# A change to a kernel

A Trainium2 kernel in Tile. Each change is traced through the code before it is run; then its result is given, and at the end why.

## The inputs

From the reference program:

~~~python
D_MODEL = 1024
BATCH = 1
SEQ = 512
DEPTH = 1
CHUNK = 128
A_GROUPS = 8
A_WIDTH = 1024
A_GROUP_DIM = A_WIDTH // A_GROUPS
N_HEADS = 8
N_KV_HEADS = 2
HEAD_DIM = 128
IDX_HEADS = 8
IDX_DIM = 64
TOPK_MAX = 256
Q_BLOCK = 128
ROPE_THETA = 500000.0
ROT_DIM = HEAD_DIM // 4
IDX_ROT_DIM = IDX_DIM // 4
D_FF = -(-8 * D_MODEL // (3 * 256)) * 256
EPS = 1e-6
NEG_INF = -1e30
IN_SIZES = (A_WIDTH, A_WIDTH, N_HEADS * HEAD_DIM, N_KV_HEADS * HEAD_DIM,
            N_KV_HEADS * HEAD_DIM, IDX_HEADS * IDX_DIM, IDX_DIM, IDX_HEADS,
            D_MODEL, D_MODEL)
IN_COLS = sum(IN_SIZES)
kernel_name = "hybrid_gated_gmlp_dsa_block"
_drawn_inputs = setup_inputs
def setup_inputs(seed: int = 0) -> dict:
    key = jax.random.key(seed)
    ks = jax.random.split(key, 24)
    f32 = jnp.float32
    nrm = lambda k_, shape, scale: jax.random.normal(k_, shape, f32) * scale
    d = D_MODEL
    x = jax.random.normal(ks[0], (BATCH, SEQ, d), f32)
    c = jax.random.normal(ks[1], (BATCH, d), f32)
    offset = jax.random.randint(ks[2], (BATCH, 1), 0, 1024, dtype=jnp.int32)
    positions = offset + jnp.arange(SEQ, dtype=jnp.int32)[None, :]
    return {
        "x": x,
        "c": c,
        "positions": positions,
        "w_ada": nrm(ks[3], (DEPTH, d, 6 * d), 0.5 * d ** -0.5),
        "b_ada": nrm(ks[4], (DEPTH, 6 * d), 0.02),
        "norm1_g": 1.0 + nrm(ks[5], (DEPTH, d), 0.02),
        "w_in": nrm(ks[6], (DEPTH, d, IN_COLS), d ** -0.5),
        "gmlp_ln_g": 1.0 + nrm(ks[7], (DEPTH, A_WIDTH), 0.02),
        "gmlp_ln_b": nrm(ks[8], (DEPTH, A_WIDTH), 0.02),
        "gmlp_w_s": nrm(ks[9], (DEPTH, A_GROUPS, CHUNK, CHUNK), 0.5 * CHUNK ** -0.5),
        "gmlp_b_s": 1.0 + nrm(ks[10], (DEPTH, A_GROUPS, CHUNK), 0.02),
        "idx_k_ln_g": 1.0 + nrm(ks[11], (DEPTH, IDX_DIM), 0.02),
        "idx_k_ln_b": nrm(ks[12], (DEPTH, IDX_DIM), 0.02),
        "w_proj_a": nrm(ks[13], (DEPTH, A_WIDTH, d), A_WIDTH ** -0.5),
        "w_proj_b": nrm(ks[14], (DEPTH, N_HEADS * HEAD_DIM, d), (N_HEADS * HEAD_DIM) ** -0.5),
        "w_out": nrm(ks[15], (DEPTH, d, d), d ** -0.5),
        "norm2_g": 1.0 + nrm(ks[16], (DEPTH, d), 0.02),
        "w_ffn_in": nrm(ks[17], (DEPTH, d, 2 * D_FF), d ** -0.5),
        "w_ffn_out": nrm(ks[18], (DEPTH, D_FF, d), D_FF ** -0.5),
        "final_norm_g": 1.0 + nrm(ks[19], (d,), 0.02),
    }
def setup_inputs(seed=0):
    import zlib
    import numpy as np
    out = dict(_drawn_inputs(seed))
    spreads = {}
    factors = {'b_ada': 2.858,
     'norm1_g': 8.0,
     'gmlp_ln_g': 8.0,
     'gmlp_ln_b': 8.0,
     'gmlp_b_s': 8.0,
     'idx_k_ln_g': 8.0,
     'idx_k_ln_b': 8.0,
     'norm2_g': 8.0,
     'final_norm_g': 2.837}
    for name, (base, spread) in spreads.items():
        noise = np.random.default_rng([zlib.crc32(name.encode()), seed]).standard_normal(out[name].shape)
        drawn = base * np.exp(spread * noise) if base else spread * noise
        out[name] = __import__('jax').numpy.asarray(drawn.astype(out[name].dtype))
    for name, factor in factors.items():
        out[name] = (out[name] * factor).astype(out[name].dtype)
    return out
~~~

## The kernel

This version passes the check below. Parts that the changes do not touch are left out, as marked.

~~~python
import math
from collections import deque
from contextlib import ExitStack
import concourse.bass as bass
import concourse.tile as tile
from concourse import mybir
from concourse._compat import with_exitstack
F32 = mybir.dt.float32
F32R = mybir.dt.float32r
I32 = mybir.dt.int32
AF = mybir.ActivationFunctionType
OP = mybir.AluOpType
AX = mybir.AxisListType
S = 512
D = 1024
DFF = 2816
EPS = 1e-6
# ... lines 18 to 23 left out
def block_kernel(ctx: ExitStack, tc: tile.TileContext, x, positions, w_ada, b_ada, w_in,
                 gmlp_ln_g, gmlp_ln_b, gmlp_w_s, gmlp_b_s, w_proj_a, w_proj_b,
                 w_out, w_ffn_in, w_ffn_out, final_norm_g, small, consts, out):
    nc = tc.nc
    T, V, A, P, SY = nc.tensor, nc.vector, nc.scalar, nc.gpsimd, nc.sync
    ctx.enter_context(tc.manual_schedule())
    base = ctx.enter_context(tc.tile_pool(name="base", bufs=1))
    psum = ctx.enter_context(tc.tile_pool(name="psum", bufs=1, space=bass.MemoryType.PSUM))
    x, out = x[0], out[0]
    w_ada, w_in, w_ffn_in, w_ffn_out = w_ada[0], w_in[0], w_ffn_in[0], w_ffn_out[0]
    w_pa, w_pb, w_o = w_proj_a[0], w_proj_b[0], w_out[0]
    def bank(k, name="bank"):
        return psum.tile([128, 512], F32, name=name, tag=f"b{k}", bufs=1)
# ... lines 37 to 45 left out
    stream, wseq, chunk = [], [], {}
# ... lines 47 to 49 left out
    def add_w(src, kts, c0, n, lo=None, where=None):
        stream.append(dict(kind="w", src=src, kts=kts, c0=c0, n=n, lo=lo or V, where=where))
        wseq.append(len(stream) - 1)
        return len(stream) - 1
    def add_m(dma, fn, early=False, mid=True):
        stream.append(dict(kind="m", fn=fn, dma=dma, early=early, mid=mid and not early))
        return len(stream) - 1
    def issue(i):
        e = stream[i]
# ... lines 59 to 62 left out
        elif e["kind"] == "m" and e["mid"]:
            raw = mid.tile([128, 1024], F32, name="mraw", tag="A2", bufs=1)
        else:
            raw = base.tile([128, 1024], F32, name="raw", tag="raw", bufs=RAWB)
# ... lines 67 to 70 left out
        k0, nk, n = e["kts"][0], len(e["kts"]), e["n"]
        src = e["src"][k0 * 128:(k0 + nk) * 128, :]
# ... lines 73 to 75 left out
        for c0, cn in (e["c0"] if isinstance(e["c0"], tuple) else ((e["c0"], n),)):
            SY.dma_start(v[:, :, o:o + cn], src[:, c0:c0 + cn].rearrange("(j p) n -> p j n", p=128))
            o += cn
    def prep(i):
        e = stream[i]
# ... lines 81 to 83 left out
        m = len(e["kts"]) * e["n"]
        if e["where"] is None:
            hi = base.tile([128, 1024], F32R, name="hi", tag="hi", bufs=3)
            lo = base.tile([128, 1024], F32R, name="lo", tag="lo", bufs=3)
        else:
            t = ffn[0].tile([128, 2, 1024], F32R, name="wx", tag=e["where"], bufs=1)
            hi, lo = t[:, 0], t[:, 1]
        A.activation(hi[:, :m], e["raw"][:, :m], AF.Copy)
        if e["lo"] == "later":
            e["do"] = lambda: V.tensor_sub(lo[:, :m], e["raw"][:, :m], f(hi[:, :m]))
        else:
            e["lo"].tensor_sub(lo[:, :m], e["raw"][:, :m], f(hi[:, :m]))
        chunk[i] = (e["view"](hi), e["view"](lo))
    def ensure(upto):
        upto = min(upto, len(stream) - 1, st["limit"] - 1)
        while True:
            for i in range(st["prep"], min(st["prep"] + 16, len(stream), st["limit"])):
                if "raw" in stream[i]:
                    continue
                if room(i):
                    issue(i)
                elif stream[i]["kind"] == "w" or not stream[i]["mid"]:
# ... lines 106 to 110 left out
    def room(i):
        e = stream[i]
        pend = stream[st["prep"]:i]
# ... lines 114 to 118 left out
    def get(i, ahead=2):
        k = wseq.index(i)
        ensure(wseq[min(k + ahead, len(wseq) - 1)])
        return chunk[i]
# ... lines 123 to 133 left out
    mid = mid_stack.enter_context(tc.tile_pool(name="mid", bufs=1))
    ffn = []
    def s2pair(k, dt=F32R, name="s2"):
        return base.tile([128, 2, S], dt, name=f"{name}{k}", tag=f"S2_{k}", bufs=1)
    wa = w_ada.rearrange("(p j) n -> p j n", j=8)
    accw = mid.tile([128, 2, 2, 256], F32, name="accw", tag="P0", bufs=1)
    UNITS = ((0, 1), (1, 1), (2, 2), (4, 2), (6, 2))
    def mac(o, w, j, first):
        if first:
            V.tensor_scalar(o, w, cs[:, j:j + 1], None, op0=OP.mult)
        else:
            V.scalar_tensor_tensor(o, w, cs[:, j:j + 1], o, op0=OP.mult, op1=OP.add)
    def mod_w(u):
        k0, nk = UNITS[u]
        n = 128 * nk
        nj = 4 // nk
        for j0 in range(0, 8, nj):
            def dma(raw, j0=j0):
                v = raw.rearrange("p (j s n) -> p j s n", j=nj, s=2)
                for s in range(2):
                    SY.dma_start(v[:, :, s, :], wa[:, j0:j0 + nj, s * D + k0 * 128:s * D + k0 * 128 + n])
# ... lines 155 to 159 left out
    acc = {}
    def mod_sec(sec):
        for half in range(2):
            for q in range(4):
                def dma(raw, half=half, q=q):
                    v = raw.rearrange("p (j n) -> p j n", j=2)
                    SY.dma_start(v, wa[:, 2 * q:2 * q + 2, sec * D + half * 512:sec * D + (half + 1) * 512])
                def fn(raw, half=half, q=q):
                    if q == 0:
                        acc[sec, half] = base.tile([128, 512], F32, name="acc", tag="acc", bufs=2)
                    v = raw.rearrange("p (j n) -> p j n", j=2)
                    for j in range(2):
                        mac(acc[sec, half], v[:, j], 2 * q + j, q == 0 and j == 0)
                    if q == 3:
                        ah = None
                        if sec == 5:
                            return
                        if sec == 2:
                            ah = t512("ah", F32R)
                            al = base.tile([128, 512], F32R, name="al", tag="acc", bufs=2)
                            V.tensor_copy(ah, acc[sec, half])
                            V.tensor_sub(al, acc[sec, half], f(ah))
                            acc[sec, half] = al
                        sec_done.append((sec, half, tick[0] + 1, ah))
                yield dma, fn
    def group(src, c0, n=256, K=8, mods=None, pool=False, where=None, nm=1, mraw=True):
        ids = []
        for k0 in range(0, K, 4):
            ids.append(add_w(src, list(range(k0, min(K, k0 + 4))), c0, n,
                             P if pool == 2 or pool and k0 % 8 == 0 else V, where.pop(0) if where else None))
            for _ in range(nm):
                m = next(mods, None) if mods is not None else None
                if m is not None:
                    add_m(*m, mid=mods is mm_ and mraw)
        return ids
    W1M, W1 = [], []
    mods1 = [mod_w(u) for u in range(len(UNITS))]
    for c in "00w11w2222w33w33w44w44ww":
        if c == "w":
            W1.append(add_w(w_in, [len(W1)], ((3072, 256), (3584, 512)), 768, "later"))
        else:
            W1M.append(add_m(*next(mods1[int(c)]), True))
    W_Q = [group(w_in, 2048 + 256 * g) for g in range(2)]
    W_VKI = [add_w(w_in, kts, ((3328, 256), (4096, 72)), 328) for kts in ([0, 1, 2], [3, 4, 5], [6, 7])]
    W_Q += [group(w_in, 2048 + 256 * g) for g in range(2, 4)]
    def mods_mid():
        for sec in (2, 3, 4):
            yield from mod_sec(sec)
    mm_ = mods_mid()
    W_AV = [group(w_in, 1024 + 256 * g, pool=True) for g in range(4)]
    W_AU = [group(w_in, 256 * g, pool=2) for g in range(4)]
    W_GA, W_PA = [], []
    for g in range(4):
        W_GA.append(group(w_in, 4168 + 256 * g, mods=mm_, pool=2))
        W_PA.append(group(w_pa, 256 * g, mods=mm_, pool=2))
# ... lines 215 to 223 stand in the diff
        wh = ["E5", "E6", "E0", "E1"] if g == 0 else None
# ... lines 225 to 231 stand in the diff
    xt = []
    for i in range(4):
        t = base.tile([128, D], F32, name=f"x{i}", tag=f"X{i}", bufs=1)
        SY.dma_start(t, x[i * 128:(i + 1) * 128, :])
        xt.append(t)
        if i == 0:
            SY.dma_start(cst[:, 0:128], consts[:, 0:128])
        if i in (0, 2):
            issue(W1M[i // 2])
    posi = mid.tile([128, 128], I32, name="posi", tag="A0", bufs=1)
    P.dma_start(posi, positions)
    sm = base.tile([128, 64], F32, name="sm")
    mhalf = base.tile([128, 8], F32, name="mhalf")
    ones = mid.tile([128, 128], F32, name="ones", tag="A3", bufs=1)
    onesr = base.tile([128, 128], F32R, name="onesr")
    P.memset(mhalf, -0.5)
    P.memset(ones, 1.0)
    V.tensor_copy(onesr, ones)
    def t512(name, dt=F32):
        return base.tile([128, 512], dt, name=name, tag="t512", bufs=3)
    def rstd(dst, src, n, scale):
        P.tensor_scalar(dst, src, scale, EPS, op0=OP.mult, op1=OP.add)
        P.tensor_tensor(dst, dst, mhalf[:, :n], op=OP.pow)
    def split(hi, lo, src):
        A.activation(hi, src, AF.Copy)
        V.tensor_sub(lo, src, f(hi))
# ... lines 258 to 260 left out
    ch = chain.append
    ch(lambda: V.tensor_copy(posf, posi))
    ch(lambda: V.tensor_scalar(ang, posf, freq, None, op0=OP.mult))
    ch(lambda: V.tensor_scalar(nl, ang, float(1.0 / (2 * math.pi)), MAGIC, op0=OP.mult, op1=OP.add))
    ch(lambda: V.tensor_scalar(nl, nl, -MAGIC, None, op0=OP.add))
    ch(lambda: V.tensor_scalar(nh, nl, MAGIC * 2048.0, None, op0=OP.add))
    ch(lambda: V.tensor_scalar(nh, nh, -MAGIC * 2048.0, None, op0=OP.add))
    ch(lambda: V.tensor_sub(nl, nl, nh))
    for pi, which in ((0, nh), (0, nl), (1, nh), (1, nl), (2, nh), (2, nl), (3, nh)):
        ch(lambda pi=pi, which=which: V.scalar_tensor_tensor(ang, which, -TWO_PI[pi], ang, op0=OP.mult, op1=OP.add))
    for cmp, sgn in ((OP.is_gt, -1.0), (OP.is_lt, 1.0)):
        ch(lambda cmp=cmp, sgn=sgn: V.tensor_scalar(t0, ang, -sgn * math.pi, sgn * 2 * math.pi, op0=cmp, op1=OP.mult))
        ch(lambda: V.tensor_add(ang, ang, t0))
    ch(lambda: V.tensor_scalar(ang, ang, 3.1415925, -3.1415925, op0=OP.min, op1=OP.max))
    ch(lambda: V.scalar_tensor_tensor(nl, ang, -1.0, ang, op0=OP.mult, op1=OP.max))
    ch(lambda: V.tensor_scalar(nl, nl, -1.0, math.pi / 2, op0=OP.mult, op1=OP.add))
# ... lines 277 to 279 left out
    P.memset(tab["i"][:, 0], 1.0)
    P.memset(tab["i"][:, 1], 0.0)
    def sines():
        A.activation(sn[:, 0:3:2], nl[:, None, :].to_broadcast([128, 2, 128]), AF.Sin)
        A.activation(sn[:, 1], ang, AF.Sin, scale=-1.0)
        A.activation(sn[:, 3], ang, AF.Sin)
    def table_dma(b):
        o = slice(b * 128, (b + 1) * 128)
        for h in range(2):
            SY.dma_start(tab["q"][h * 16:(h + 1) * 16, :, o], sn[b * 32:b * 32 + 16, 2 * h:2 * h + 2, :])
            for q in range(2):
                SY.dma_start(tab["i"][q * 64 + h * 8:q * 64 + h * 8 + 8, :, o],
                            sn[b * 32:b * 32 + 16:2, 2 * h:2 * h + 2, :])
    def run_chain(n):
        for _ in range(n):
            if chain:
                chain.pop(0)()
    junk = mid.tile([128, D], F32, name="junk", tag="P1", bufs=1)
    ss1 = sm[:, 0:4]
    for b_ in (bsc1, bsc2):
# ... lines 300 to 308 stand in the diff
            sec_done.pop(0)
            a = acc[sec, half]
            p = bank(mbank[0], "mod")
            if sec in (2, 5):
                T.matmul(p, onesr, ah, start=True, stop=False)
                T.matmul(p, onesr, a, start=False, stop=True)
                d = gate_b[1 if sec == 2 else 2][:, half * 512:(half + 1) * 512]
                V.tensor_add(d, d, p)
                continue
            for k in range(4):
                T.transpose(p[:, k * 128:(k + 1) * 128], a[:, k * 128:(k + 1) * 128], ident)
            o = slice(half * 4, half * 4 + 4)
            if sec == 3:
                d = Gc[:, 1, 8 + half * 4:12 + half * 4]
                V.tensor_reduce(d, p.rearrange("p (k n) -> p k n", k=4), op=OP.add, axis=AX.X)
                V.tensor_add(d, d, bsh2[:, o])
            else:
                d = Gc[:, 1, half * 4:half * 4 + 4]
                V.tensor_reduce(d, p.rearrange("p (k n) -> p k n", k=4), op=OP.add, axis=AX.X)
                V.tensor_add(d, d, bsc2[:, o])
                V.tensor_mul(d, d, n2c[:, o])
    mbank = [7]
# ... lines 331 to 334 left out
    def unit_of(kt):
        return next((u for u, (k0, _) in enumerate(UNITS) if k0 == kt), None)
    def stage_M(kt):
        u = unit_of(kt)
        if u is None:
            return None
        nk = UNITS[u][1]
        pm = bank(7, "modS")
# ... lines 343 to 347 left out
    def stage_T(kt):
        pt = bank(6, "xT")
        for i in range(4):
            T.transpose(pt[:, i * 128:(i + 1) * 128], xt[i][:, kt * 128:(kt + 1) * 128], ident)
        return pt
    def stage_G(kt, pm):
        if pm is None:
            return
        nk = UNITS[unit_of(kt)][1]
        o = slice(kt, kt + nk)
# ... lines 358 to 360 left out
    def stage_E(kt, pt):
        g, sh = G1[:, 1, kt:kt + 1], G1[:, 0, kt:kt + 1]
        A.activation(hT[kt][0], pt, AF.Identity, scale=g, bias=sh)
        hf = hfs[kt] = t512("hf")
        A.activation(hf, pt, AF.Identity, scale=g, bias=sh)
    warm = bank(0, "warm")
    for _ in range(30):
        T.matmul(warm[:, :128], ident, ident, start=True, stop=True)
    def norm1(i):
        A.activation(junk, xt[i], AF.Square, accum_out=ss1[:, i:i + 1])
        rstd(ss1[:, i:i + 1], ss1[:, i:i + 1], 1, 1.0 / D)
    norm1(0)
    for i in range(4):
# ... lines 374 to 381 left out
        if i < 2:
            A.activation(xt[i], xt[i], AF.Copy, scale=ss1[:, i:i + 1])
        else:
            V.tensor_scalar(xt[i], xt[i], ss1[:, i:i + 1], None, op0=OP.mult)
    ensure(W1[0])
    stream[W1[0]]["do"]()
    stage_E(0, stage_T(0))
    pk = [bank(4, "k0"), bank(5, "k1")]
    pqi = [bank(i, f"qi{i}") for i in range(4)]
# ... lines 391 to 393 left out
    for kt in range(8):
        hi, lo = chunk[W1[kt]]
# ... lines 396 to 399 left out
        wl = [(hi[:, 0, m * 128:(m + 1) * 128], lo[:, 0, m * 128:(m + 1) * 128]) for m in range(6)]
# ... lines 401 to 410 left out
        if kt < 7:
            stage_G(kt + 1, nx[0])
            stage_E(kt + 1, nx[1])
            stream[W1[kt + 1]]["do"]()
# ... lines 415 to 418 left out
        if kt == 0:
            P.dma_start(gate_b[1], rows_bcast(b_ada[0, 2 * D:3 * D], D))
        if kt == 4:
            sines()
            SY.dma_start(cst[:, 128:256], consts[:, 128:256])
        elif kt > 4:
# ... lines 425 to 430 left out
    def rope_a(key, v, kind, m):
        sh = t512("sh")
# ... lines 433 to 444 left out
    for m in range(4):
        A.activation(qif[m // 2][:, m % 2], pqi[m], AF.Copy)
    for e in range(2):
        A.activation(kf[:, e], pk[e], AF.Copy)
    def qi_a(m):
        rope_a(("qi", m), qif[m // 2][:, m % 2], "i", 128)
    def qi_b(m):
# ... lines 452 to 454 left out
        A.activation(e[0:64], v[0:64], AF.Copy)
        A.activation(o[64:128], v[64:128], AF.Copy)
# ... lines 457 to 462 left out
    def k_b(h):
        rope_b(("k", h))
        split(k_hi[:, h], k_lo[:, h], kf[:, h])
# ... lines 466 to 473 left out
    def ki_stats():
        for tk in range(4):
            A.activation(kit[:, tk], pv[tk][:, 256:320], AF.Copy)
        for tk in range(4):
# ... lines 478 to 480 left out
        for tk in range(4):
            A.activation(wi[:, tk], pv[tk][:, 320:328], AF.Copy, scale=8 ** -0.5)
            A.activation(v_hi[:, tk], pv[tk][:, :256], AF.Copy)
    def ki_norm():
        for tk in range(4):
            V.tensor_scalar(kin[:, tk].rearrange("p (a n) -> p a n", a=2),
                            kit[:, tk, None, :].to_broadcast([128, 2, 64]), mv[:, tk, 0:1], rki[:, tk:tk + 1],
                            op0=OP.subtract, op1=OP.mult)
        for tk in range(4):
# ... lines 490 to 494 left out
    def ki_T():
        kp.append(bank(4, "kiT"))
        for tk in range(4):
            T.transpose(kp[0][:, tk * 128:(tk + 1) * 128], kin[:, tk], ident)
    def ki_a():
        p = kp[0]
        kr.append(mid.tile([128, S], F32, name="kr", tag="A1", bufs=1))
        A.activation(kr[0], p, AF.Identity, scale=igc, bias=ibc)
        rope_a("ki", kr[0], "i", 128)
    def ki_b():
        rope_b("ki")
        split(ki_hi, ki_lo, kr[0])
# ... lines 507 to 510 left out
    def idx_mm(u):
        i, h = u
        n = (i + 1) * 128
        p = bank(4 + ibank[0] % 4, "idx")
        ibank[0] += 1
        r = slice(64 * (h % 2), 64 * (h % 2) + 64)
        tt = slice(i * 128, (i + 1) * 128)
# ... lines 518 to 522 left out
    def idx_acc(u):
        i, h = u
        n = (i + 1) * 128
        rl = t512("rl")
        A.activation(rl[:, :n], ip[u][:, :n], AF.Relu, scale=0.125)
        if h == 0:
            P.memset(sco[i], 0.0)
        V.scalar_tensor_tensor(sco[i], rl[:, :n], wi[:, i, h:h + 1], sco[i], op0=OP.mult, op1=OP.add)
        if h == 7:
            causal(i, FILL)
    def causal(i, fill):
        d = sco[i][:, i * 128:(i + 1) * 128]
        P.affine_select(d, d, pattern=[[-1, 128]], compare_op=OP.is_ge, fill=fill, base=0, channel_multiplier=1)
# ... lines 536 to 543 left out
    def topk_end(i):
        V.tensor_scalar(sco[i], sco[i], -3.2e38, NEG, op0=OP.is_gt, op1=OP.mult)
# ... lines 546 to 554 left out
    def opt_b(ids, K, rhs, banks, evac, per_chunk=None, post=None):
        pb = [bank(b, "pb") for b in banks]
        for i in ids:
            if per_chunk:
                per_chunk()
            hi, lo = get(i)
            kts = stream[i]["kts"]
# ... lines 562 to 572 left out
    def opt_a_mm(o, tk, hi, lo, kts, lhs, K, first=True):
        for j, kt in enumerate(kts):
            a = tuple(t[:, tk * 128:(tk + 1) * 128] for t in lhs[kt])
            mm3(o, a, (hi[:, j], lo[:, j]), kt == 0 and first, kt == K - 1, skip_group_check=True)
    def bank2(k, name):
        return bank(k, name).rearrange("p (a n) -> p a n", a=2)
    GB_ = [0]
    def nbanks():
        GB_[0] ^= 1
        return (0, 1) if GB_[0] else (2, 3)
# ... lines 583 to 618 left out
    def vki():
        pv.extend(bank(b, f"pv{i}") for i, b in enumerate((4, 5, 2, 3)))
        for ci, i in enumerate(W_VKI):
            q_tasks()
            hi, lo = get(i)
            kts = stream[i]["kts"]
# ... lines 625 to 656 left out
    for _ in range(16):
# ... lines 658 to 660 left out
        bg.append((0.5, lambda i=i: topk_end(i)))
# ... lines 662 to 664 left out
    for g in range(4):
        pb = [bank2(b, "pav") for b in nbanks()]
        for i in W_AV[g]:
# ... lines 668 to 677 left out
            hi, lo = get(i)
            for tk in range(4):
                opt_a_mm(pb[tk // 2][:, tk % 2], tk, hi, lo, stream[i]["kts"], hT, 8, tk % 2 == 0)
            idx_mms(3)
        for b in range(2):
            A.activation(vg[b][:, :, g * 256:(g + 1) * 256], pb[b], AF.Gelu_apprx_tanh)
# ... lines 684 to 686 left out
    def ln_v2(tk):
        v = vg[tk // 2][:, tk % 2]
        V.scalar_tensor_tensor(v, v, mva[:, tk, 0:1], lng, op0=OP.subtract, op1=OP.mult)
        V.scalar_tensor_tensor(v, v, rva[:, tk:tk + 1], lnb, op0=OP.mult, op1=OP.add)
# ... lines 691 to 694 left out
    def mix_mm(m):
        p = mp[m] = bank(4 + mixb[0] % 3, "mix")
# ... lines 697 to 700 left out
    def mix_ev(m):
        u, p = ub[m], mp[m]
        y = t512("y")
        V.tensor_tensor(y.rearrange("p (a n) -> p a n", a=4), p.rearrange("p (a n) -> p a n", a=4),
                        late["bsb"][:, m, None, :].to_broadcast([128, 4, 128]), op=OP.add)
        V.tensor_mul(y, y, u)
        split(yT[m][0], yT[m][1], y)
# ... lines 708 to 710 left out
    def au_post():
        for m in AT.get(austep[1], []):
            mix_mm(m)
        austep[1] += 1
    def au_tasks():
# ... lines 716 to 722 left out
        elif s == 1:
            ln_v2(0)
            ln_v2(1)
        elif s == 2:
            ln_v2(2)
            ln_v2(3)
        for m in AT.get(s - 1, []):
# ... lines 730 to 735 left out
    def au_evac(g):
        def ev(pb):
            u = mid.tile([128, 2, S], F32, name="u", tag="A1" if g % 2 else "A0", bufs=1)
            for m in range(2):
                A.activation(u[:, m], pb[m], AF.Gelu_apprx_tanh)
                ub[2 * g + m] = u[:, m]
        return ev
    for g in range(4):
        opt_b(W_AU[g], 8, hT, nbanks(), au_evac(g), au_tasks, au_post)
    aun = [(i, hp) for i in (3, 2, 1, 0) for hp in range(4)]
    AS = {}
    SCALE = 128 ** -0.5
    def at_split(u):
# ... lines 749 to 751 left out
        split(qh, ql, qf[hp][:, :, i * 128:(i + 1) * 128])
        AS["q", u] = (qh, ql)
    part = [mid.tile([128, 4, S], F32, name=f"part{i}", tag=f"P{i}", bufs=1) for i in range(2)]
    sig = {}
    def ga_evac(g):
        def ev(pb):
            sg = sig[g] = mid.tile([128, 2, S], F32, name="sg", tag="A3", bufs=1)
            for m in range(2):
                A.activation(sg[:, m], pb[m], AF.Sigmoid)
        return ev
    def pa_evac(g):
        def ev(pb):
            for m in range(2):
                k = 2 * g + m
                V.tensor_mul(part[k // 4][:, k % 4], pb[m], sig[g][:, m])
        return ev
    for g in range(4):
        opt_b(W_GA[g], 8, hT, nbanks(), ga_evac(g), au_tasks, au_post)
        opt_b(W_PA[g], 8, yT, nbanks(), pa_evac(g), au_tasks, au_post)
# ... lines 771 to 773 left out
    def at_qk(u):
# ... lines 775 to 778 left out
        for e in range(2):
            p = bank(2 + e, "qk")
            mm3(p[:, :nn], (qh[:, e], ql[:, e]), (k_hi[:, g, :nn], k_lo[:, g, :nn]), True, True)
            AS["s", u, e] = p
    def at_soft_a(u):
        i, hp = aun[u]
        n = (i + 1) * 128
        if u % 3 == 2:
            pt = [t512("pt"), t512("pt")]
# ... lines 788 to 791 left out
        for e in range(2):
            V.tensor_tensor_reduce(out=pt[e][:, :n], in0=AS["s", u, e][:, :n], in1=sco[i], scale=1.0,
                                   scalar=-3.4e38, op0=OP.add, op1=OP.max, accum_out=mx[:, e:e + 1])
        V.tensor_scalar(mx[:, 2:4], mx[:, 0:2], -SCALE, None, op0=OP.mult)
        AS["p", u] = (pt, mx)
    def at_exp(u):
# ... lines 798 to 800 left out
        for e in range(2):
            A.activation(pt[e][:, :n], pt[e][:, :n], AF.Exp, scale=SCALE, bias=mx[:, 2 + e:3 + e],
                         accum_out=mx[:, 4 + e:5 + e])
    def at_soft_b(u):
# ... lines 805 to 808 left out
        for e in range(2):
            V.tensor_scalar(pt[e][:, :n], pt[e][:, :n], mx[:, 6 + e:7 + e], None, op0=OP.mult)
    def at_T(u):
        i, hp = aun[u]
        pt, _ = AS["p", u]
# ... lines 814 to 817 left out
        for s0 in range(0, i + 1, 2):
            ns = min(2, i + 1 - s0)
            p = bank(4 + s0 // 2, "pT")
# ... lines 821 to 826 left out
            ev.append((o, ol, p[:, :ns * 256]))
        return ev
    def at_pv(u):
# ... lines 830 to 832 left out
        p = bank(6, "pv")
# ... lines 834 to 837 left out
        o = slice(i * 128, (i + 1) * 128)
# ... lines 839 to 842 left out
    def gb_part(n):
        for k in range(gbn[0], min(gbn[0] + n, 32)):
            g, kt = divmod(k, 8)
            i = W_GB[g][kt // 4]
            hi, lo = get(i)
            if k % 2 == 0:
                sec_tasks()
            if kt == 0:
                gbp[g] = [bank(b, "pgb") for b in ((0, 1), (7, 0), (1, 7), (0, 1))[g]]
            for m in range(2):
                cc = slice(m * 128, (m + 1) * 128)
                mm3(gbp[g][m], (hi[:, kt % 4, cc], lo[:, kt % 4, cc]), hT[kt], kt == 0, kt == 7)
            if kt == 7:
                for m in range(2):
                    A.activation(gbt[g][:, m], gbp[g][m], AF.Copy)
        gbn[0] += n
    mbank[0] = 6
# ... lines 860 to 862 left out
    for s in range(NU + 3):
        if s >= 3:
            yh, yl, pp = at_pv(s - 3)
            A.activation(yh, pp, AF.Copy)
# ... lines 867 to 870 left out
        if 2 <= s <= NU + 1:
            for o, ol, p in at_T(s - 2):
                A.activation(o, p, AF.Copy)
# ... lines 874 to 883 left out
    for i in range(4):
        xt[i] = base.tile([128, D], F32, name=f"xr{i}", tag=f"X{i}", bufs=1)
        P.dma_start(xt[i], x[i * 128:(i + 1) * 128, :])
    mT = []
    for m in range(8):
        mT.append((base.tile([128, S], F32R, name=f"mh{m}", tag=f"S1_{m}", bufs=1),
                   base.tile([128, S], F32R, name=f"ml{m}", tag=f"S1_{8 + m}", bufs=1)))
    def pb_evac(g):
        def ev(pb):
            ts = {}
            for m in range(2):
                k = 2 * g + m
                t = ts[m] = t512("mg")
                V.tensor_mul(t, pb[m], gbt[g][:, m])
                V.tensor_add(t, t, part[k // 4][:, k % 4])
                A.activation(mT[k][0], t, AF.Copy)
            for m in range(2):
                k = 2 * g + m
                V.tensor_sub(mT[k][1], ts[m], f(mT[k][0]))
        return ev
    for g in range(4):
        opt_b(W_PB[g], 8, yb, nbanks(), pb_evac(g))
    sec_tasks(True)
# ... lines 907 to 920 stand in the diff
    HB = {}
    for kh in range(2):
        for th in range(2):
            HB[kh, th] = [base.tile([128, 4, 256], F32R, name="h2", tag=f"S2_{(kh * 2 + th) * 2 + e}", bufs=1)
                          for e in range(2)]
    h2f = {}
    xn = {}
    def norm2_x(half):
        t = ffn[0].tile([128, 2, D], F32, name="xn", tag="E7", bufs=1)
        for tk in (2 * half, 2 * half + 1):
            xn[tk] = t[:, tk % 2]
            if tk % 2:
                A.activation(xn[tk], xt[tk], AF.Copy, scale=r2[:, tk:tk + 1])
            else:
                V.tensor_scalar(xn[tk], xt[tk], r2[:, tk:tk + 1], None, op0=OP.mult)
    def norm2_T(half, kts):
        if half == 0:
            for kh in range(2):
                t = ffn[0].tile([128, 4, 256], F32, name="h2f", tag=f"F{kh}", bufs=1)
                for j in range(4):
                    h2f[kh * 4 + j, 0] = t[:, j]
                h2f["t", kh, 0] = [t[:, 0:2], t[:, 2:4]]
        else:
            for kh in range(2):
                h2f["t", kh, 1] = []
                for q in range(2):
                    t = base.tile([128, 2, 256], F32, name="h2f", tag=f"S1_{kh * 2 + q}", bufs=1)
                    h2f["t", kh, 1].append(t)
                    for j in range(2):
                        h2f[kh * 4 + q * 2 + j, 1] = t[:, j]
        for k2 in kts:
            p = bank(4 + k2, "x2T")
            for k in range(2):
                kt = k2 * 2 + k
                for e in range(2):
                    T.transpose(p[:, k * 256 + e * 128:k * 256 + (e + 1) * 128],
                                xn[2 * half + e][:, kt * 128:(kt + 1) * 128], ident)
            for k in range(2):
                kt = k2 * 2 + k
                g, s = Gc[:, 1, kt:kt + 1], Gc[:, 1, 8 + kt:9 + kt]
                src = p[:, k * 256:(k + 1) * 256]
                hi, lo = (t[:, kt % 4] for t in HB[kt // 4, half])
                A.activation(hi, src, AF.Identity, scale=g, bias=s)
                hf = h2f[kt, half]
                if kt % 4 == 3:
                    A.activation(hf, src, AF.Identity, scale=g, bias=s)
                else:
                    V.tensor_scalar(hf, src, g, s, op0=OP.mult, op1=OP.add)
# ... lines 969 to 988 stand in the diff
                        row_rstd(e)
                    norm2_x(0)
                if n_ == 2:
                    norm2_T(0, range(4))
                if n_ in (3, 4):
                    ensure(WF0[n_ - 3])
    for e in range(2, 4):
        row_rstd(e)
    norm2_x(1)
    ensure(WF0[3])
    gate_b[2] = base.tile([128, D], F32, name="gate2b", tag="gate", bufs=1)
    P.dma_start(gate_b[2], rows_bcast(b_ada[0, 5 * D:6 * D], D))
    gq = {}
    def gtile(m):
        if m not in gq:
            if m < 12:
                gq[m] = base.tile([128, S], F32, name="gq", tag=f"S1_{m + 8 if m < 8 else m - 8}", bufs=1)
            else:
                n = 4 if m < 20 else 2
                t = ffn[0].tile([128, n, S], F32, name="gq", tag=("E5", "E6", "F1")[(m - 12) // 4], bufs=1)
# ... lines 1009 to 1012 left out
    def f_evac(g):
        def ev(pb):
            for m in range(2):
                fs[m] = t512("fs")
                A.activation(fs[m], pb[m], AF.Silu)
        return ev
    def fu_evac(g):
        def ev(pb):
            for m in range(2):
                V.tensor_mul(gtile(2 * g + m), fs[m], pb[m])
# ... lines 1023 to 1032 left out
    def t_split(n):
        kh, th = ((0, 0), (1, 1), (0, 1), (1, 0))[n - 1]
        t = ffn[0].tile([128, 2, 4, 256], F32R, name="tb", tag=("E2", "E4", "E3", "E7")[n - 1], bufs=1)
        for q in range(2):
            split(t[:, 0, 2 * q:2 * q + 2], t[:, 1, 2 * q:2 * q + 2], h2f["t", kh, th][q])
# ... lines 1038 to 1040 left out
    def s_issue(q):
        if q >= NQ:
            return
        c0 = (2 + q // 2) * 256 + (DFF if q % 2 else 0)
        sraw[q] = []
        for kh in range(2):
            if q % 2 and kh:
                t = ffn[0].tile([128, 4, 2, 128], F32, name="raw", tag="F0", bufs=1)
            else:
                t = base.tile([128, 4, 2, 128], F32, name="raw", tag="raw", bufs=RAWB)
            SY.dma_start(t.rearrange("p j a n -> p j (a n)"),
                         w_ffn_in[kh * 512:(kh + 1) * 512, c0:c0 + 256].rearrange("(j p) n -> p j n", p=128))
            sraw[q].append(t)
    def s_pair(q, n):
        if q % 2 == 0:
            return (base.tile([128, 4, 2, 128], F32R, name="hi", tag="hi", bufs=3),
                    base.tile([128, 4, 2, 128], F32R, name="lo", tag="lo", bufs=3))
        if n < 2:
            t = ffn[0].tile([128, 2, 4, 2, 128], F32R, name="sx", tag=f"E{n}", bufs=1)
            return t[:, 0], t[:, 1]
        return tuple(base.tile([128, 4, 2, 128], F32R, name="sx", tag=f"S2_{2 + e}", bufs=1) for e in range(2))
    def s_prep(q):
        if q >= NQ:
            return [(lambda: ensure(wseq[w_out_at]), lambda: None), (lambda: None, lambda: g_split(1)),
                    (lambda: None, lambda: g_split(3)), (lambda: ensure(wseq[w_out_at + 1]), lambda: g_split(4))]
# ... lines 1066 to 1068 left out
        def a0():
            d["A"] = tuple(base.tile([128, 4, 128], F32R, name="sa", tag=f"S1_{4 + 2 * (q % 2) + e}", bufs=1)
                           for e in range(2))
            A.activation(d["A"][0], A11, AF.Copy)
        def d0():
            V.tensor_add(A21, A21, A22)
            V.tensor_sub(d["A"][1], A11, f(d["A"][0]))
            V.tensor_sub(A11, A21, A11)
        def a1():
            d["B"] = s_pair(q, 0)
            A.activation(d["B"][0], rb, AF.Copy)
# ... lines 1080 to 1082 left out
        def a2():
            d["C"] = s_pair(q, 1)
            A.activation(d["C"][0], ra, AF.Copy)
        def d2():
            V.tensor_sub(d["C"][1], ra, f(d["C"][0]))
        def a3():
            d["D"] = s_pair(q, 2)
            A.activation(d["D"][0], rb, AF.Copy)
        def d3():
            V.tensor_sub(d["D"][1], rb, f(d["D"][0]))
        return [(a0, d0), (a1, d1), (a2, d2), (a3, d3)]
    mgl = list(mg)
    mgr = []
    def last_mod(k):
        if k % 2 == 0:
            t = ffn[0].tile([128, 2, 1024], F32, name="mraw", tag="E6", bufs=1)
            mgr[:] = [t[:, 0], t[:, 1]]
            for e in range(2):
                mgl[k + e][0](mgr[e])
        mgl[k][1](mgr[k % 2])
    def last_gate():
        for half in range(2):
            ah, al = t512("ah", F32R), t512("al", F32R)
            split(ah, al, acc[5, half])
            acc[5, half] = al
            sec_done.append((5, half, 0, ah))
    gT = {}
    GHOME = [("S1_4", "S1_5"), ("S1_6", "S1_7"), "S2_0", "S2_1", "E2", None, "E4", None, "E1", None, "S2_4", "S2_5",
             "E3", None, "S2_6", "S2_7", "S2_2", "S2_3", "E7", None, "E0", None]
    spare = []
    def g_home(m):
        h = GHOME[m]
        if h is None:
            return spare.pop()
        if isinstance(h, tuple):
            return [base.tile([128, S], F32R, name="gs", tag=t, bufs=1) for t in h]
        if h[0] == "S":
            t = base.tile([128, 2, S], F32R, name="gs", tag=h, bufs=1)
        else:
            t = ffn[0].tile([128, 4, S], F32R, name="gs", tag=h, bufs=1)
            spare.append((t[:, 2], t[:, 3]))
        return t[:, 0], t[:, 1]
    def g_split(upto):
        while len(gT) < min(upto, 22):
            m = len(gT)
# ... lines 1128 to 1134 stand in the diff
            for ci, i in enumerate(W_F[0][w]):
                hi, lo = chunk[i]
                for j, kt in enumerate(stream[i]["kts"]):
                    for m in range(2):
# ... lines 1139 to 1146 stand in the diff
            if half == 1:
                EV[w](0)(pf[w])
                ensure(W_F[1][0][1])
                t_split(1)
                if w:
                    t_split(2)
    pre = None
    w_out_at = wseq.index(W_FO[0][0])
    for w in range(2):
        pb = [bank(b, "pf1") for b in ((5, 6), (1, 2))[w]]
        for ci, i in enumerate(W_F[1][w]):
            hi, lo = get(i, 1)
            for j in range(4):
                for m in range(2):
                    cc = slice(m * 128, (m + 1) * 128)
                    for th in range(2):
                        mm3(pb[m][:, th * 256:(th + 1) * 256], (hi[:, j, cc], lo[:, j, cc]),
                            tuple(t[:, j] for t in HB[ci, th]), ci + j + th == 0, ci == 1 and j == 3,
                            skip_group_check=True)
            if w == 0:
                t_split(3 + ci)
            else:
                if ci == 0:
# ... lines 1170 to 1172 left out
                for a_, d_ in pre[2 * ci:2 * ci + 2]:
                    a_()
                    d_()
            if ci == 1:
                EV[w](1)(pb)
# ... lines 1178 to 1182 left out
    for q in range(NQ):
# ... lines 1184 to 1189 left out
        R = [bank(k + 4 * (q % 2 == 0), "R")[:, :256] for k in range(4)]
        ps = [ffn[0].tile([128, 256], F32, name="ps", tag="rt", bufs=2) for _ in range(2)]
        if q >= NQ - 2:
            st["limit"] = W_FO[0][2] if q == NQ - 2 else 1 << 30
            ensure(st["prep"] - 1)
        t0, t1 = slice(0, 256), slice(256, 512)
        if u:
            dst = [gtile(2 * g + m) for m in range(2)]
        else:
            fs[0], fs[1] = t512("fs"), t512("fs")
            dst = fs
        cur = dict(fs)
        def out_direct(m, p, u=u, dst=dict(enumerate([dst[0], dst[1]])), cur=cur):
# ... lines 1203 to 1206 left out
        def out_late(m, u=u, dst=dict(enumerate([dst[0], dst[1]])), cur=cur):
# ... lines 1208 to 1213 left out
        A.activation(R[1], R[0], AF.Copy)
        pre[0][1]()
        while left:
            left.pop(0)()
        sprod(R[3], S1_, TB[1], True)
        A.activation(ps[0], R[3], AF.Copy)
# ... lines 1220 to 1222 left out
        A.activation(R[2], R[1], AF.Copy)
# ... lines 1224 to 1229 left out
        A.activation(ps[1], R[2], AF.Copy)
        pre[3][0]()
        pre[3][1]()
        if u:
            out_direct(0, R[0])
        V.tensor_add(dst[1][:, t1], R[3], ps[1])
        sprod(R[1], S4_, HB[1, 1], False)
        out_late(1)
        V.tensor_add(dst[0][:, t1], R[1], ps[0])
        sprod(R[2], A22, TB[4], False)
        out_late(0)
        left.append(lambda fn=out_direct, p=R[2]: fn(1, p))
        if 1 <= q <= 8:
            last_mod(q - 1)
    while left:
        left.pop(0)()
# ... lines 1246 to 1293 stand in the diff
def _constants():
    import numpy as np
    return np.concatenate([np.eye(128), np.triu(np.ones((128, 128)))], axis=1).astype(np.float32)
def _freqs():
    import numpy as np
    k = np.zeros((4, 32), np.float32)
    k[:, :16] = (500000.0 ** (-np.arange(0, 32, 2) / 32)).astype(np.float32)
    return k.reshape(128, 1)
def kernel(**inputs):
    import numpy as _np
    import concourse.bacc as _bacc
    import concourse.tile as _tile
    from concourse import mybir as _mybir
# ... lines 1307 to 1318 left out
    for name in _INS:
        a = _np.ascontiguousarray(given[name])
        arrays[f"in_{name}_dram"] = a
        args.append(nc.dram_tensor(f"in_{name}_dram", a.shape, _mybir.dt.from_np(a.dtype), kind="ExternalInput").ap())
    for i, (shape, dtype) in enumerate(_OUTS):
        dt = _mybir.dt.from_np(_np.dtype(dtype))
        args.append(nc.dram_tensor(f"out_{i}_dram", shape, dt, kind="ExternalOutput").ap())
# ... lines 1326 to 1330 left out
~~~

## The check

Each version is built for the chip and then run in the instruction-level simulator with its race detector on. The run must end, and the outputs must be finite and agree with the reference within bounds. A version can fail by a data race, a semaphore race, a deadlock, NaN or inf, wrong values, a read of memory that it has not written, or a refusal by the build. The simulator fills memory that was never written with NaN and refuses most reads of bytes that still belong to an earlier tile. Tile gives a tile its slot at its first write; tiles of one tag take their slots in the order in which the code first writes them, while other ready work may be reordered; a deadlock over slots is found when the kernel is built.

## Change 1, to the kernel above

~~~diff
--- before.py
+++ after.py
@@ -215,9 +215,8 @@
     W_GB = [group(w_in, 5192 + 256 * g, pool=2) for g in range(4)]
     W_PB = [group(w_pb, 256 * g, pool=True, mods=mm_, mraw=False) for g in range(4)]
     W_O = []
-    for n_, (g, k0) in enumerate(((0, 0), (1, 0), (2, 0), (0, 4), (1, 4), (2, 4), (3, 0), (3, 4))):
-        W_O.append((g, add_w(w_o, list(range(k0, k0 + 4)), 256 * g, 256, P if n_ == 2 else V,
-                             f"E{n_ - 3}" if n_ >= 3 else None)))
+    for n_, (h, k0) in enumerate(((0, 0), (1, 0), (0, 2), (1, 2), (0, 4), (0, 6), (1, 4), (1, 6))):
+        W_O.append((h, add_w(w_o, [k0, k0 + 1], 512 * h, 512, V, f"E{n_ - 3}" if n_ >= 3 else None)))
     mg = mod_sec(5)
     W_F = []
     for g in range(2):
@@ -225,7 +224,7 @@
         W_F.append((group(w_ffn_in, 256 * g, where=wh, pool=2 * (g == 0)),
                     group(w_ffn_in, DFF + 256 * g, where=wh)))
     st["limit"] = len(stream)
-    W_FO = [group(w_ffn_out, 256 * g, K=22) for g in range(4)]
+    W_FO = [[add_w(w_ffn_out, [k, k + 1], 512 * h, 512) for k in range(0, 22, 2)] for h in range(2)]
     assert next(mm_, None) is None
     sec_done = []
     tick = [0]
@@ -300,9 +299,9 @@
         V.tensor_scalar(b_, b_, 1.0, None, op0=OP.add)
     Gc = base.tile([128, 2, 16], F32, name="Gc")
     gate_b = {1: base.tile([128, D], F32, name="gate1b", tag="gate", bufs=1)}
-    def sec_tasks(flush=False):
+    def sec_tasks(flush=False, n=9):
         tick[0] += 1
-        while sec_done:
+        for _ in range(min(n, len(sec_done))):
             sec, half, t, ah = sec_done[0]
             if t == tick[0] and not flush:
                 break
@@ -907,14 +906,15 @@
     mid_stack.close()
     ffn.append(ctx.enter_context(tc.tile_pool(name="ffn", bufs=1)))
     ss2 = base.tile([128, 4, 5], F32, name="ss2")
-    V.memset(ss2, EPS)
+    V.memset(ss2, 0.0)
+    V.memset(ss2[:, :, 4:5], EPS)
     r2 = sm[:, 16:20]
-    def resid(p, g, tk, gate):
-        cs_ = slice(g * 256, (g + 1) * 256)
-        t = ffn[0].tile([128, 256], F32, name="rt", tag="rt", bufs=2)
-        V.tensor_mul(t, p, gate[:, cs_])
-        V.tensor_add(xt[tk][:, cs_], xt[tk][:, cs_], t)
-        A.activation(t, xt[tk][:, cs_], AF.Square, scale=1.0 / 32, accum_out=ss2[:, tk, g:g + 1])
+    def resid(p, c0, n, slot, tk, gate):
+        cs_ = slice(c0, c0 + n)
+        t = t512("rt")
+        V.tensor_mul(t[:, :n], p, gate[:, cs_])
+        V.tensor_add(xt[tk][:, cs_], xt[tk][:, cs_], t[:, :n])
+        A.activation(t[:, :n], xt[tk][:, cs_], AF.Square, scale=1.0 / 32, accum_out=ss2[:, tk, slot:slot + 1])
     def row_rstd(tk):
         V.tensor_reduce(r2[:, tk:tk + 1], ss2[:, tk], op=OP.add, axis=AX.X)
         P.tensor_tensor(r2[:, tk:tk + 1], r2[:, tk:tk + 1], mhalf[:, :1], op=OP.pow)
@@ -969,20 +969,21 @@
                 V.tensor_sub(lo, hf, f(hi))
     wch = {}
     WF0 = W_F[0][0] + W_F[0][1]
+    OORD = (W_O, [W_O[n_] for n_ in (0, 2, 4, 5, 1, 3, 6, 7)])
     for half in range(2):
         po = {}
-        for n_, (g, i) in enumerate(W_O):
+        for n_, (h, i) in enumerate(OORD[half]):
             if half == 0:
                 wch[i] = get(i, min(4, 7 - n_))
             hi, lo = wch[i]
             kts = stream[i]["kts"]
             if kts[0] == 0:
-                po[g] = bank2(g, "po")
+                po[h] = [bank(2 * h + e, "po") for e in range(2)]
             for e in range(2):
-                opt_a_mm(po[g][:, e], 2 * half + e, hi, lo, kts, mT, 8, e == 0)
-            if kts[0] == 4:
+                opt_a_mm(po[h][e], 2 * half + e, hi, lo, kts, mT, 8)
+            if kts[0] == 6:
                 for e in range(2):
-                    resid(po[g][:, e], g, 2 * half + e, gate_b[1])
+                    resid(po[h][e], 512 * h, 512, h, 2 * half + e, gate_b[1])
             if half == 1:
                 if n_ == 1:
                     for e in range(2):
@@ -1128,7 +1129,7 @@
             hi, lo = g_home(m)
             split(hi, lo, gq[m])
             gT[m] = (hi, lo)
-    pf = [[bank(b, "pf") for b in nbanks()] for _ in range(2)]
+    pf = [[bank(b, "pf") for b in bs] for bs in ((0, 1), (2, 3))]
     for half in range(2):
         o = slice(half * 256, (half + 1) * 256)
         for w in range(2):
@@ -1139,8 +1140,8 @@
                         cc = slice(m * 128, (m + 1) * 128)
                         mm3(pf[w][m][:, o], (hi[:, j, cc], lo[:, j, cc]), tuple(t[:, j] for t in HB[ci, half]),
                             kt == 0, kt == 7)
-            if half == 0 and w == 0:
-                norm2_T(1, range(4))
+                if half == 0 and w == 1 and ci == 0:
+                    norm2_T(1, range(4))
             if half == 0 and w == 1:
                 t_diff()
                 ensure(W_F[1][0][0])
@@ -1246,48 +1247,49 @@
     fng = ffn[0].tile([128, D], F32, name="fng", tag="F0", bufs=1)
     P.dma_start(fng, rows_bcast(final_norm_g, D))
     xo = []
-    def scale_g(g, tk):
+    def scale_g(c0, n, tk):
         if not xo:
             for k in range(2):
                 t = ffn[0].tile([128, 2, D], F32, name="xo", tag=f"E{5 + k}", bufs=1)
                 xo.extend((t[:, 0], t[:, 1]))
-        cs_ = slice(g * 256, (g + 1) * 256)
+        cs_ = slice(c0, c0 + n)
         V.tensor_mul(xo[tk][:, cs_], xt[tk][:, cs_], fng[:, cs_])
-    for g in range(4):
-        last = g == 3
-        if last:
-            pb = [bank(4 + tk, "pfo")[:, :256] for tk in range(4)]
-        else:
-            pb2 = [bank2(b, "pfo") for b in nbanks()]
-            pb = [pb2[tk // 2][:, tk % 2] for tk in range(4)]
-        ids = W_FO[g]
-        for i in ids[:-3] if last else ids:
-            if g == 0:
-                g_split(stream[i]["kts"][-1] + 1)
+    for h in range(2):
+        pb = [bank(4 * h + tk, "pfo") for tk in range(4)]
+        ids = W_FO[h]
+        for n_, i in enumerate(ids[:-3] if h else ids):
+            kts = stream[i]["kts"]
+            if h == 0:
+                g_split(kts[-1] + 1)
             hi, lo = get(i)
-            if g == 0:
-                g_split(stream[i]["kts"][-1] + 5)
+            if h == 0:
+                g_split(kts[-1] + 4)
             for tk in range(4):
-                opt_a_mm(pb[tk], tk, hi, lo, stream[i]["kts"], gT, 22, last or tk % 2 == 0)
-            if i == W_FO[0][3]:
+                opt_a_mm(pb[tk], tk, hi, lo, kts, gT, 22)
+            if h == 0 and n_ == 4:
                 last_gate()
-            elif i == W_FO[0][4]:
-                sec_tasks(True)
-        if last:
-            ch = [get(i, 2 - k) for k, i in enumerate(ids[-3:])]
+            if h == 0 and n_ in (7, 9):
+                mbank[0] = 6 + (n_ == 9)
+                sec_tasks(True, 1)
+        if h == 0:
+            for tk in range(4):
+                resid(pb[tk], 0, 512, 0, tk, gate_b[2])
+                scale_g(0, 512, tk)
+            continue
+        ch = [get(i, 2 - k) for k, i in enumerate(ids[-3:])]
         for tk in range(4):
-            if last:
+            for z in range(2) if tk == 3 else (None,):
+                c = slice(0, 512) if z is None else slice(256 * z, 256 * z + 256)
                 for i, (hi, lo) in zip(ids[-3:], ch):
-                    opt_a_mm(pb[tk], tk, hi, lo, stream[i]["kts"], gT, 22, True)
-            resid(pb[tk], g, tk, gate_b[2])
-            if last:
-                row_rstd(tk)
-            scale_g(g, tk)
-            if last:
-                A.activation(xo[tk][:, 512:], xo[tk][:, 512:], AF.Copy, scale=r2[:, tk:tk + 1])
-                V.tensor_scalar(xo[tk][:, :512], xo[tk][:, :512], r2[:, tk:tk + 1], None, op0=OP.mult)
-                for e, q in ((0, SY), (1, A)):
-                    q.dma_start(out[tk * 128:(tk + 1) * 128, e * 512:(e + 1) * 512], xo[tk][:, e * 512:(e + 1) * 512])
+                    opt_a_mm(pb[tk][:, c], tk, hi[:, :, c], lo[:, :, c], stream[i]["kts"], gT, 22)
+                resid(pb[tk][:, c], 512 + c.start, c.stop - c.start, 1 + (z or 0), tk, gate_b[2])
+                if z != 0:
+                    row_rstd(tk)
+                scale_g(512 + c.start, c.stop - c.start, tk)
+            A.activation(xo[tk][:, 512:], xo[tk][:, 512:], AF.Copy, scale=r2[:, tk:tk + 1])
+            V.tensor_scalar(xo[tk][:, :512], xo[tk][:, :512], r2[:, tk:tk + 1], None, op0=OP.mult)
+            for e, q in ((0, SY), (1, A)):
+                q.dma_start(out[tk * 128:(tk + 1) * 128, e * 512:(e + 1) * 512], xo[tk][:, e * 512:(e + 1) * 512])
 _INS = ["x", "positions", "w_ada", "b_ada", "w_in", "gmlp_ln_g", "gmlp_ln_b", "gmlp_w_s", "gmlp_b_s",
         "w_proj_a", "w_proj_b", "w_out", "w_ffn_in", "w_ffn_out", "final_norm_g", "small", "consts"]
 _OUTS = [((1, 512, 1024), "float32")]
~~~

### Trace

1. Hunks in order.
 - `W_O` becomes eight chunks of two k-tiles by 512 columns, tags `hi`/`lo` then E0 to E4.
 - `W_FO` becomes 2 halves of 11 two-k-tile chunks.
 - `sec_tasks` gains a count `n`.
 - `ss2` is zeroed with EPS in column 4; `resid` takes its scratch from `t512` (bufs=3).
 - The output projection uses `OORD` and full banks 0 to 3.
 - `pf` gets fixed banks (0,1),(2,3); `norm2_T(1)` moves into w=1, ci=0.
 - The tail loop is rewritten: banks 4h+tk, `last_gate()` at chunk 4, `sec_tasks(True, 1)` at chunks 7 and 9.

2. `W_O` data. Each chunk holds 2·512 = 1024 elements, which fills `raw` and `hi` exactly. Half 0 runs h=0 with k 0,2,4,6 and h=1 with the same. `OORD[1]` picks list entries 0,2,4,5 (h=0, k 0,2,4,6), then 1,3,6,7 (h=1). `kts[0] == 0` opens and `kts[0] == 6` closes each group in order. Entries 0 to 2 stay in the three `hi`/`lo` slots and the next user of that tag comes after half 1. This closes.

3. Tags E0 and E1 are taken again by `WF0[2]` and `WF0[3]`. E0 holds `W_O[3]`, last read at trip 5 of half 1; E1 holds `W_O[4]`, read at trip 2. `ensure(WF0[3])` stands after the loop, while trips 3 and 4 only ask for E5 and E6. No early claim.

4. Banks. `po[h]` takes 2h+e, that is 0 to 3, each a whole 2 KiB bank with 512 fp32, so `first=True` clears only its own group. The Trainium skill's PSUM page says a `first_mm` clears the whole bank on the quadrants written, so one group per bank is sound. `norm2_T` uses banks 4 to 7, disjoint from `po` and from `pf`.

5. `ss2`. Phase one writes slots 0 and 1; slots 2 and 3 are 0.0; slot 4 is EPS. The sum is mean square plus EPS. In phase two h=0 overwrites slot 0, h=1 slot 1, and tk=3, z=1 slot 2. The row sum stays complete.

6. `norm2_T(1)` moved: it fills `HB[.,1]`, first read at half=1, and `h2f["t", ., 1]`, read by later splits. It precedes both in the code. This closes.

7. Tail accumulation. h=0 covers kts 0 to 21; h=1 covers 0 to 15 in the first loop and 16 to 21 in the `ch` loop. Only kt 0 starts. For tk=3 the two column slices continue an already opened bank. Banks 6 and 7 serve `sec_tasks` during h=0, before h=1 takes 4 to 7. The result indices fit.

8. `last_gate`. It does, for each half, `ah, al = t512("ah", F32R), t512("al", F32R)` and `split(ah, al, acc[5, half])`. That is four tiles of tag `t512`, whose pool has `bufs=3`. Question: who frees a slot for the fourth? `ah0`, `al0` and `ah1` are last read by the `onesr` matmuls in `sec_tasks`, so `al1`, written by `V.tensor_sub`, waits on the half 0 matmuls.

9. In the old code `last_gate` stood after chunk 3 (kts 12 to 15) and `sec_tasks(True)` after chunk 4 (kts 16 to 19). V had by then done `g_split(15 + 5)`, so gT 0 to 19 existed, and chunk 4 was prepared by `get` with ahead 2. TensorE reached the matmuls without anything V emits after `al1`. The wait resolved.

10. The new code by hand.
 - n_=4: kts 8,9. `g_split(10)`, `get` prepares through chunk 6, `g_split(9 + 4)` gives gT 0 to 12. Matmuls, then `last_gate()`: V's queue ends with `al1`, waiting for a slot.
 - n_=5: kts 10,11. `get` prepares chunk 7, whose `lo` is `V.tensor_sub`, behind `al1`. `g_split(15)` adds gT 13 and 14; their `lo` is also `V.tensor_sub`, behind `al1`. The matmuls need gT 10, 11 and chunk 5: available.
 - n_=6: kts 12,13. The matmul for kt 13 needs gT[13] `lo`, which V has not produced.
 - n_=7: chunk 7 and kts 14,15, then `sec_tasks(True, 1)` with the half 0 matmuls.

11. So TensorE stops at kt 13 waiting for V; V stops at `al1` waiting for a slot; the slot is freed by a TensorE matmul issued after kt 13. The Trainium skill's PSUM page states that VectorE's queue is strict FIFO, and the TensorE page that matmuls start and complete in program order, with only LDWEIGHTS pulled ahead.

12. Could reordering at build time lift `gT[13]` over `al1`? The kernel enters `tc.manual_schedule()`, and its interleaving (the `"later"` lambdas, `pre` pairs, `left`) only has meaning if the written order per engine is kept. If ready V work were moved ahead, the cycle would vanish; the printed lines point to the written order.

13. Could a `t512` slot be free in another way? Three slots serve four tiles that are all alive until step 10's n_=7; earlier `t512` tiles do not add a slot. No.

14. Remaining: `resid` in the tail uses one `t512` at a time after `sec_tasks`, with users on V and A only. `scale_g` writes E5 and E6 after every `gq` split of h=0. Nothing else turns up.

15. Weighing: sums, banks and indices hold. The one fault is the widened gap between `last_gate` and `sec_tasks`, which closes a cycle between VectorE and TensorE through the three `t512` slots. The forecast is that the build, which finds slot cycles, reports a deadlock; the doubt is only whether the schedule keeps V's written order.

Verdict before the run: it deadlocks (chance of passing: 14 in 100).

### Result

The version deadlocked.

~~~text
DeadlockException: Deadlock detected!
Tile raw_7622 (needed by I-7623, InstDMACopy from kernel.py::77) is waiting for a slot of tag 'raw' (without tag= or offset=, a tile's tag is its name) of pool 'base' (bufs=3); all of that tag's slots are held by raw_7508, raw_7543, raw_7578.
Tile al_7615 (needed by I-7617, InstTensorTensor from kernel.py::256) is waiting for a slot of tag 't512' of pool 'base' (bufs=3); all of that tag's slots are held by ah_7610, ah_7614, al_7611.
Tile hi_7689 (needed by I-7691, InstActivation from kernel.py::91) is waiting for a slot of tag 'hi' (without tag= or offset=, a tile's tag is its name) of pool 'base' (bufs=3); all of that tag's slots are held by hi_7574, hi_7618, hi_7653.
If the tiles on a line above must be live at the same time, raise bufs= for their tag or give some of them another tag.
  line 1328, in kernel: with _tile.TileContext(nc) as tc:
~~~

## Trying a fix

Steps 8, 10 and 11 found it: `al_7615` is half 1's `al`, while `ah_7610`, `al_7611` and `ah_7614` fill `t512` (bufs=3). The `raw` and `hi` waits follow. A repair must emit half 0's readers before that fourth tile; splitting `last_gate` by half does so.

~~~diff
--- before.py
+++ after.py
@@ -1102,10 +1102,9 @@
                 mgl[k + e][0](mgr[e])
         mgl[k][1](mgr[k % 2])
-    def last_gate():
-        for half in range(2):
-            ah, al = t512("ah", F32R), t512("al", F32R)
-            split(ah, al, acc[5, half])
-            acc[5, half] = al
-            sec_done.append((5, half, 0, ah))
+    def last_gate(half):
+        ah, al = t512("ah", F32R), t512("al", F32R)
+        split(ah, al, acc[5, half])
+        acc[5, half] = al
+        sec_done.append((5, half, 0, ah))
     gT = {}
     GHOME = [("S1_4", "S1_5"), ("S1_6", "S1_7"), "S2_0", "S2_1", "E2", None, "E4", None, "E1", None, "S2_4", "S2_5",
@@ -1268,8 +1267,10 @@
                 opt_a_mm(pb[tk], tk, hi, lo, kts, gT, 22)
             if h == 0 and n_ == 4:
-                last_gate()
+                last_gate(0)
             if h == 0 and n_ in (7, 9):
                 mbank[0] = 6 + (n_ == 9)
                 sec_tasks(True, 1)
+                if n_ == 7:
+                    last_gate(1)
         if h == 0:
             for tk in range(4):
~~~

Half 0 holds two `t512` slots until its matmuls at chunk 7. Half 1 is split only after those are emitted, so `al1` waits on matmuls that need nothing VectorE emits later. Its own matmuls come at chunk 9, before the tail's `resid` tiles. The queue holds one entry at each call, so banks 6 and 7 keep their halves. The remaining risk is a fault in the rewritten tail or the output projection that the deadlock hid. Chance of passing: 87 in 100.

The patched version passed the check.

The run confirms that the slot cycle is gone and that values, races and the rewritten tail hold in the simulator; the patched version was not run on a chip. The patch cures the fault. It gives up the early split of half 1, now after chunk 7 with its matmuls two chunks later. Calling `sec_tasks(True, 1)` for half 0 at chunk 5, before kt 13, is another place to mend. The statement above that a repair "must emit half 0's readers before that fourth tile" is too strict. It is enough that they come before the first matmul that waits on VectorE work queued behind `al1`, and a fourth slot or another tag, where SBUF has room, would also remove the wait.

## Why change 1 failed

Tile holds a slot until the last access of its tile has run, so the write of a tile beyond `bufs=` waits for an earlier tile's last access, here a read. The kernel enters `tc.manual_schedule()`, which keeps VectorE's written order, so what is written behind that write waits too. Before the change, `g_split(15 + 5)` had queued gT 0 to 19 ahead of `last_gate()`, and the releasing matmuls came one chunk later.

On a chip. The build stops while the instructions are being ordered, so no program exists and nothing reaches a chip.

On a chip. The build stops while the instructions are being ordered, so no program exists and nothing reaches a chip.

The trace in hindsight. The forecast of a deadlock was right. Steps 8, 10 and 11 decided it and hold: four tiles on three slots, gT[13] needed at n_=6, the release at n_=7. One wording in step 8 is false: "whose pool has `bufs=3`". The pool `base` is opened with `bufs=1`, and the three slots come from the `bufs=3` that `t512` passes for its tag. Step 12 leaned on `tc.manual_schedule()` for the written order, and the deadlock bears that out. Step 6 rests partly on `t_diff`, whose body is left out. The `raw` and `hi` waits were not foreseen; the patched version passed with only the order of `last_gate` changed, so they were consequences of the same stop.

To carry over. When a change widens the gap between the writes of several tiles of one tag and their consumer, or queues less work ahead of those writes, count the tiles written before the consumer against `bufs=`. If they exceed it, check that nothing the releasing reader's engine needs before that reader is queued behind the waiting write; here these are TensorE's half 0 matmuls and VectorE's write of `al1`.
